# A change to a kernel

A Trainium2 kernel in raw Bass. Each change is traced through the code before it is run; then its result is given, and at the end why.

## The inputs

From the reference program:

~~~python
D_MODEL = 1024
BATCH = 1
SEQ = 256
DEPTH = 2
GRID_W = 64
CTX_LEN = 256
EPS = 1e-6
F32 = jnp.float32
MLA_HEADS = 4
MLA_Q_RANK = 256
MLA_KV_RANK = 128
MLA_NOPE = 64
MLA_ROPE = 32
MLA_V = 64
MLA_QK = MLA_NOPE + MLA_ROPE
Q_BLOCK = 128
ROPE_BASE = 10000.0
HG_HEADS = 4
HG_DK = 64
HG_DV = 64
ML_HEADS = 4
ML_DK = 64
ML_DV = 64
RT_HEADS = 4
RT_DK = 64
RT_DV = 64
CHUNK = 64
N_BRANCH = 4
BRANCH_W = 256
D_FF = 4 * D_MODEL
IN_SIZES = (
    MLA_Q_RANK, MLA_KV_RANK, MLA_ROPE,
    HG_HEADS * HG_DK, HG_HEADS * HG_DV, HG_HEADS * HG_DK, HG_HEADS * HG_DK, HG_HEADS * HG_DV,
    ML_HEADS * ML_DK, ML_HEADS * ML_DK, ML_HEADS * ML_DV, ML_HEADS * ML_DV, 4 * ML_HEADS,
    RT_HEADS * RT_DK, RT_HEADS * RT_DK, RT_HEADS * RT_DV, RT_HEADS * RT_DV,
    N_BRANCH * D_MODEL,
)
IN_WIDTH = sum(IN_SIZES)
kernel_name = 'hybrid_mla_hgrn2_mlstm_retention_dit'
~~~

The reference program's inputs, by name, type and shape:

~~~text
x: float32 [1, 256, 1024]
c: float32 [1, 1024]
ctx: float32 [1, 256, 1024]
c_ctx: float32 [1024]
w_mod: float32 [2, 1024, 6144]
b_mod: float32 [2, 6144]
norm1_g: float32 [2, 1024]
norm2_g: float32 [2, 1024]
w_in: float32 [2, 1024, 7856]
mla_qa_g: float32 [2, 256]
mla_kva_g: float32 [2, 128]
w_uq: float32 [2, 256, 384]
w_ukv: float32 [2, 128, 512]
mla_qn_g: float32 [2, 96]
mla_kn_g: float32 [2, 96]
hg_lb_raw: float32 [2, 256]
hg_norm_g: float32 [2, 64]
ml_gate_b: float32 [2, 16]
ml_norm_g: float32 [2, 64]
rt_decay_logit: float32 [2, 2, 4]
rt_norm_g: float32 [2, 64]
w_branch: float32 [2, 4, 256, 1024]
w_out: float32 [2, 1024, 1024]
w_ff1: float32 [2, 1024, 4096]
w_ff2: float32 [2, 4096, 1024]
~~~

## The kernel

This version passes the check below. Parts that the changes do not touch are left out, as marked.

~~~python
from contextlib import ExitStack
import concourse.bass as bass
from concourse import mybir
ALU = mybir.AluOpType
ACT = mybir.ActivationFunctionType
F32 = mybir.dt.float32
F32R = mybir.dt.float32r
BF16 = mybir.dt.bfloat16
U16 = mybir.dt.uint16
AX_X = mybir.AxisListType.X
P = 128
D = 1024
KD = D // P
# ... lines 14 to 43 left out
    def up(self, event):
        self.count += 1
        self.events[event] = self.count
        return self.sem, 1
    def at(self, event):
        return self.sem, self.reached.get(event, 1)
# ... lines 50 to 104 left out
            plan += [("in", l, n)] + extra(l, "in", n)
        plan += gate_blocks(l, HG)
        plan += [("in", l, "kv"), ("in", l, "ql")] + gate_blocks(l, ML, [0]) + [("up", l)]
        plan += gate_blocks(l, ML, [1, 2, 3])
        for n in (RT, MLA):
            plan += gate_blocks(l, n)
        plan += [("out", l, b) for b in range(4)]
        plan += [ff_block(l, 0), ff_block(l, 1)]
        for f in range(FF_STEPS):
            plan += ([ff_block(l, f + 2)] if f + 2 < FF_STEPS else []) + extra(l, "ff", f)
    return plan
PAR = {}
_at = 0
for _n, _w in (("g1", KD), ("g2", KD), ("bmod", 48), ("qa", 2), ("kva", 1), ("qn", 1), ("kn", 1), ("hgn", 1),
               ("mln", 1), ("rtn", 1), ("lb", 4), ("gb", 16), ("dec", 8)):
    PAR[_n] = (_at, _at + _w)
    _at += _w
NPAR = _at
TF = {}
_at = 0
for _n, _w in (("ident", 128), ("ones", 128), ("upto", 128), ("from", 128), ("rotm", 128),
               ("rotr", 128), ("eps", 1), ("sel", 32), ("sel16", 16)):
    TF[_n] = (_at, _at + _w)
    _at += _w
NTF = _at
TB = {"mf": (0, 512), "mb": (512, 1024), "qm": (1024, 1024 + 7 * 128)}
TB["pair"] = (1920, 1920 + 7 * 128)
NTB = 2816
NTR = 4 * 512 + 512
def build(nc, io, reached):
    with ExitStack() as ctx:
        def sb(name, cols, dt=F32):
            return ctx.enter_context(nc.sbuf_tensor(name, [P, cols], dt))
        signals = {}
        def signal(name):
            signals[name] = Signal(ctx.enter_context(nc.semaphore(name)), reached.get(name, {}))
            return signals[name]
        whi = [sb(f"whi{i}", KD * 256, F32R)[:, :] for i in range(2)]
        tf = sb("tf", NTF)
        tb = sb("tb", NTB, BF16)
        pair_mask = tb[:, TB["pair"][0]:TB["pair"][1]].bitcast(U16)
        par = sb("par", 2 * NPAR)
        SQ = sb("SQ", 2 * T)[:, :].rearrange("p (a t) -> p a t", a=2)
        RS = sb("RS", 2 * T)[:, :].rearrange("p (a t) -> p a t", a=2)
# ... lines 149 to 154 stand in the diff
        lden = sb("lden", 16)
        cs = sb("cs", KD * 2)
        wide = sb("wide", KD * 46)[:, :].rearrange("p (k c) -> p k c", k=KD)
        mrow = sb("mrow", 256)[:, :]
        modt = sb("modt", 2 * 96)
        coef = sb("coef", 2 * 32)
        lbt = sb("lbt", 16)
        small = sb("small", 256)
        sm = sb("sm", 64)
        with ExitStack() as shared:
            H, OUT, ACC, arena, X, ring = [shared.enter_context(nc.sbuf_tensor(name, [P, units * T], F32))
                                  for name, units in (("H", KD), ("OUT", 4), ("ACC", KD), ("arena", 45), ("X", KD),
                                                      ("ring", SLOTS * SLOT // T))]
        parts = ctx.enter_context(nc.sbuf_tensor("parts", [P, (3 * KD + 4 + 45 + SLOTS * SLOT // T) * T], F32R))
        X = X[:, :].rearrange("p (k t) -> p k t", k=KD)
        H = H[:, :].rearrange("p (k t) -> p k t", k=KD)
        ACC = ACC[:, :].rearrange("p (k t) -> p k t", k=KD)
        OUT = OUT[:, :].rearrange("p (n j t) -> p n j t", n=2, j=2)
        PS = [ctx.enter_context(nc.psum_tensor(f"ps{b}", [P, T], F32)) for b in range(ROTATING + 2)]
        def unit(i, n=1):
            return arena[:, i * T:(i + n) * T]
        def tab(name, rows=P):
            a, b = TF[name]
            return tf[0:rows, a:b]
        def tabb(name):
            a, b = TB[name]
            return tb[:, a:b]
        def prm(l, name, rows=P):
            a, b = PAR[name]
            return par[0:rows, l * NPAR + a:l * NPAR + b]
        csv = cs[:, :].rearrange("p (k s) -> p k s", k=KD)
        modv = modt[:, :].rearrange("p (l m s) -> p l m s", l=2, m=48)
        coefv = coef[:, :].rearrange("p (l w k s) -> p l w k s", l=2, w=2, k=KD)
        def conditions(k, i):
            return wide[:, k, 14 - 2 * i:46 - 2 * i]
        def first_block(i):
            return unit(4 * i, 4).rearrange("p (k c) -> p k c", k=KD)
        def part(i, n):
            return parts[:, i * T:(i + n) * T]
        HID_HI, HID_LO = [part(i, 16).rearrange("p (m t) -> p m t", m=16) for i in (20, 36)]
        H_HI, H_LO = [part(i, KD).rearrange("p (k t) -> p k t", k=KD) for i in (52, 12)]
        W_PARTS = [(part(60, 4), part(8, 4)), (part(0, 4), part(4, 4))]
        NR = unit(8, KD).rearrange("p (k t) -> p k t", k=KD)
        def ff_parts(l, f):
# ... lines 199 to 253 left out
        QL_SQ = [SQ[:, 1, :], RS[:, 0, :]]
# ... lines 255 to 273 left out
        s_sq = signal("squares")
        s_sum = signal("squares_summed")
        s_nrm = signal("normed")
# ... lines 277 to 339 left out
        for n, key in enumerate(plan):
            slot_count[n % SLOTS] += 16 * len(sources(key))
            ready.append(slot_count[n % SLOTS])
        def weights(pe, key, cols=None):
# ... lines 344 to 348 left out
        def read(eng, name):
            eng.wait_ge(*product.at(name))
            return bank_of(name)
        def freed(name, sig, event):
            new_frees[name] = (sig, event)
# ... lines 354 to 359 left out
        def _(pe):
            turn = [0]
            holder = {}
            def bank(name, fixed=None):
                b = ROTATING + fixed if fixed is not None else turn[0] % ROTATING
                turn[0] += fixed is None
                before = holder.get(b)
                if before is not None and frees:
                    sig, event = frees[before]
                    pe.wait_ge(*signals[sig].at(event))
                holder[b] = name
                new_banks[name] = b
                return PS[b]
            def dense(name, w, cols, rhs, kt, n, m=P):
                ps = bank(name)
# ... lines 375 to 384 left out
            def parted(key, l, part, j, x_hi, x_lo, n, first=None, m=P):
                w_hi, w_lo = split(l, part)
                ps = bank(key)
# ... lines 388 to 407 left out
            def proj(l, name, j):
# ... lines 409 to 411 left out
                if name in VALUES:
                    ps = bank(key)
# ... lines 414 to 419 left out
            def gate_products(l):
                new_last[("in", l, "mg")] = ("mgp", l)
                pe.wait_ge(*s_ml.at(("mg", l)))
                ps = bank(("mgp", l))
# ... lines 424 to 428 left out
            def gate_columns(l):
                pe.wait_ge(*s_pa.at(("mgc", l)))
                ps = bank(("mg", l, 0))
                for i in range(4):
                    last = pe.matmul(ps[:, i * 16:(i + 1) * 16], SG[0:32, 0, i * P:(i + 1) * P], tab("sel16", 32),
# ... lines 434 to 441 left out
            def modulation(key):
# ... lines 443 to 445 left out
                ps = bank(("mrow", pack), fixed=1) if i == 0 else PS[ROTATING + 1]
                modulate_rows(ps, w, i, i == 0, key == pack_end(pack)).then_inc(*product.up(key))
                new_last[key] = key
            def modulation_columns(pack):
                n = pack[2]
                pe.wait_ge(*s_row.at(("row", pack)))
                ps = bank(("mcol", pack))
                for j in range(2):
                    last = pe.matmul(ps[:, j * 2 * n:(j + 1) * 2 * n], mrow[:, j * P:(j + 1) * P], tab("sel")[:, 0:2 * n],
                                     start=True, stop=True)
                last.then_inc(*product.up(("mcol", pack)))
            def first_rows(i):
                if i == 0:
                    pe.wait_ge(*s_sil.at("wide"))
                ps = bank(("mrow", i), fixed=-2 + i % 2)
                for x in range(2):
                    pe.wait_ge(s_first[2 * i + x].sem, 16)
                    last = modulate_rows(ps, first_block(2 * i + x), x, x == 0, x == 1)
                last.then_inc(*product.up(("mrow", i)))
            def first_columns(i):
                pe.wait_ge(*s_row.at(("row", i)))
                ps = bank(("mcol", i), fixed=1)
                for j in range(2):
                    a = 256 * (i % 2) + j * P
                    last = pe.matmul(ps[:, 4 * j:4 * j + 4], SQ[:, 0, a:a + P], tab("sel")[:, 0:4], start=True, stop=True)
                last.then_inc(*product.up(("mcol", i)))
            def first_products(l):
                tiles = [(bank((name, l, j)), name, j) for name, j in FIRST_TILES]
                if l == 0:
                    first_columns(0)
                for k in range(KD):
                    pair = k // 2 + 1 if l == 0 and k % 2 == 0 and k // 2 + 1 < FIRST else None
                    if pair:
                        first_rows(pair)
                    pe.wait_ge(*s_h.at(("h", l, 0, k)))
                    for ps, name, j in tiles:
                        w_hi, w_lo = [w[:, k, j * P:(j + 1) * P] for w in split(l, ("in", name))]
                        if k % 4 == 0:
                            pe.wait_ge(*s_ml.at(("w", l, ("in", name), k // 4)))
                        pe.matmul(ps[:, :], w_hi, M_HI[:, k, :], start=(k == 0), stop=False)
                        pe.matmul(ps[:, :], w_lo, M_HI[:, k, :], start=False, stop=False)
                    if pair:
                        first_columns(pair)
                    pe.wait_ge(*s_hl.at(("ml", l, k)))
                    for ps, name, j in tiles:
                        w_hi = split(l, ("in", name))[0][:, k, j * P:(j + 1) * P]
                        last = pe.matmul(ps[:, :], w_hi, M_LO[:, k, :], start=False, stop=(k == KD - 1))
                        if k == KD - 1:
                            last.then_inc(*product.up((name, l, j)))
                            new_last[("in", l, name)] = (name, l, j)
            def norm_sum(l, w):
# ... lines 497 to 504 stand in the diff
                    last = pe.matmul(ps[0:m, s * P:(s + 1) * P], columns[:, s:s + 1].broadcast_to([P, m]),
                                     tab("ident"), start=True, stop=True)
                last.then_inc(*product.up(key))
            def merge(l, n, ms=range(KD)):
                nt = T if l == 0 else LAT
                last_round = 1 if l == 0 else 0
                for m in ms:
                    j, i = divmod(m, 2)
                    slot = weights(pe, ("gate", l, n, j))
                    wb = slot[:, 2048:2560].rearrange("p (k c) -> p k c", k=2)
                    parted(("gt", l, n, m), l, ("gate", n, j), i, M_HI, M_LO, nt)
                    if m == 0:
                        pe.wait_ge(*(s_oa.at(("copied", n, l, last_round)) if n == MLA else s_og.at(("og", n, l, last_round))))
                    dense(("br", l, n, m), wb, i * P, OUT[:, n % 2], 2, nt)
                    if i:
                        new_last[("gate", l, n, j)] = ("br", l, n, m)
                    else:
                        for key in extra(l, "gate", (n, j)):
                            modulation(key)
            def branch_turn(n, l, g):
                pe.wait_ge(*s_ov.at(("on", n, l, g)))
                ps = bank(("ot", n, l, g))
                for j in range(2):
                    for i in range(2):
                        last = pe.transpose(ps[:, (2 * j + i) * P:(2 * j + i + 1) * P],
                                            RS[:, g, (2 * i + j) * P:(2 * i + j + 1) * P], tab("ident"))
                last.then_inc(*product.up(("ot", n, l, g)))
            def hgrn_level(l, L):
                nch = 4 if l == 0 else 2
                if L == 0:
                    pe.wait_ge(*s_hd.at(("kf", l)))
                    q, k = QT, KT
                else:
                    q, k = QS[LEVELS.index(L) % 2], KT
                    if L > 1:
                        pe.wait_ge(*s_hd.at(("dec", l, L)))
                for c in range(nch):
                    if L and c % 2 == 0:
                        pe.wait_ge(*s_hm.at(("mask", l, L, c // 2)))
                    ps = bank(("hl", l, L, c))
                    w = 64 if 0 < L <= 32 else P
                    for h in range(HEADS):
                        for x in range(0, P, w):
                            t = slice(c * P + x, c * P + x + w)
                            last = pe.matmul(ps[x:x + w, h * P + x:h * P + x + w], k[:, h, t], q[:, h, t],
                                             start=True, stop=True)
                    last.then_inc(*product.up(("hl", l, L, c)))
            def hgrn_cross(l):
                nseg = 2 if l == 0 else 1
                pe.wait_ge(*s_hd.at(("dec", l, 128)))
                for j in range(2):
                    for d in range(2):
                        ps = bank(("h128", l, j, d))
# ... lines 558 to 568 left out
                for h in range(HEADS):
                    ps = bank(("h256", l, h))
# ... lines 571 to 574 left out
            def hgrn_values(l):
# ... lines 576 to 579 left out
                for g in range(rounds):
                    ps = bank(("o", HG, l, g), fixed=g)
                    for i in range(2):
                        for h in range(HEADS):
                            for step in range(done, done + steps):
                                j, k = divmod(step, KD)
                                if k == 0:
                                    pv = bank(("rv", l, j))
# ... lines 588 to 605 left out
            def mlstm_rows(l):
                pe.wait_ge(*s_lv.at(("before", l, 1, 3)))
                ps = bank(("lF", l))
                out = ps[:, 0:32].rearrange("p (s d h) -> p s d h", s=4, d=2)
                pe.matmul(ps[:, 0:32], tab("ones"), lbefore.rearrange("p s d h -> p (s d h)"), start=True, stop=False)
                pe.matmul(out[:, :, 0, :], tab("upto"), logf[:, :, 0, :], start=False, stop=False)
                last = pe.matmul(out[:, :, 1, :], tab("from"), logf[:, :, 1, :], start=False, stop=True)
                last.then_inc(*product.up(("lF", l)))
            def mlstm_turn(l):
                for r, src in enumerate((GP, FP)):
                    pe.wait_ge(*s_lv.at(("cols", l, r)))
                    ps = bank(("lT", l, r))
                    for s in range(4):
                        last = pe.transpose(ps[0:64, s * P:(s + 1) * P], src[:, s, :], tab("ident"))
                    last.then_inc(*product.up(("lT", l, r)))
            def scores3(key, l, k, q, h):
                r = 64 * (h % 2)
                for b in range(3 if l == 0 else 2):
                    ps = bank((key, l, h, b))
# ... lines 625 to 630 left out
            def mlstm(l):
                nt = T if l == 0 else LAT
                pe.wait_ge(*s_lv.at(("rows", l)))
                ps = bank(("lm", l))
                for s in range(nt // P):
                    last = pe.transpose(ps[:, s * 64:(s + 1) * 64], RS[0:64, 1, s * P:(s + 1) * P],
                                        tab("ident", 64)[:, 0:64])
                last.then_inc(*product.up(("lm", l)))
                for h in range(HEADS):
                    for d in range(2):
                        ps = bank(("lM", l, h, d))
                        one = tab("ident")[32 * d:32 * d + 4, 32 * d + h:32 * d + h + 1].broadcast_to([4, P])
                        pe.matmul(ps[:, 0:nt], one, RS[32 * d:32 * d + 4, 0, 0:nt],
# ... lines 644 to 649 left out
            def mlstm_values(l, h):
                for d in range(2):
                    ps = bank(("lo", l, h, d))
# ... lines 653 to 664 left out
            def retention_turn(l):
                pe.wait_ge(*s_pv.at(("rk", l, 1)))
                for x, src in enumerate((RQ, RK)):
                    ps = bank(("rr", l, x))
                    pe.matmul(ps[:, :].rearrange("p (j t) -> p j t", j=2), tab("rotr"), src[:, :, 0:LAT],
                              start=True, stop=True).then_inc(*product.up(("rr", l, x)))
            def retention(l):
                merge(l, ML, ML_FILL[0])
                pe.wait_ge(*s_rv.at(("rot", l, 1)))
                outs = [bank(("o", RT, l, g), fixed=g) for g in range(2 if l == 0 else 1)]
# ... lines 675 to 690 left out
            def mla_heads(l):
# ... lines 692 to 694 left out
                ps = bank(("kvs", l))
                for s in range(4):
                    last = pe.matmul(ps[:, s:s + 1], SQ[:, 0, s * P:(s + 1) * P], tab("ones")[:, 0:1],
# ... lines 698 to 700 left out
                ps = bank(("qls", l))
                for s in range(nq):
                    for j in range(2):
                        last = pe.matmul(ps[:, s:s + 1], QL_SQ[j][:, s * P:(s + 1) * P], tab("ones")[:, 0:1],
# ... lines 705 to 708 left out
                spread(("kvb", l), aroot[:, 0:4], 4)
                spread(("qlb", l), aroot[:, 4:8], nq)
# ... lines 711 to 715 left out
                for h in range(HEADS):
                    ps = bank(("ak", l, h))
                    pe.matmul(ps[0:64, :], w[:, h, 0, :], AKV, start=True, stop=True)\
                        .then_inc(*product.up(("ak", l, h)))
                for s in range(4):
                    ps = bank(("av", l, s))
# ... lines 722 to 725 left out
                for x in range(2):
                    n = nt if x == 0 else T
                    for h in range(HEADS):
                        pe.wait_ge(*s_aa.at(("hsq", l, x, h)))
                        ps = bank(("ahs", l, x, h))
                        pe.matmul(ps[0:QK, 0:n], tab("ones", QK)[:, 0:QK], AP_[h][0:QK, 0:n], start=True, stop=True)\
                            .then_inc(*product.up(("ahs", l, x, h)))
                merge(l, ML, [4])
            def mla_turn(l, x, j):
                src = (AQ, AK)[x]
                pe.wait_ge(*s_av.at(("hn", l, x, 2 * j + 1)))
                ps = bank(("ar", l, x, j))
                pe.matmul(ps[0:QK, :].rearrange("p (j t) -> p j t", j=2), tab("rotm", QK)[:, 0:QK],
                          src[0:QK, 2 * j:2 * j + 2, 0:LAT], start=True, stop=True)\
                    .then_inc(*product.up(("ar", l, x, j)))
            def mla_scores(l, h, g):
                if h + g == 0:
                    pe.wait_ge(*s_av.at(("rope", l, 1, 1)))
                for i in range(2):
                    q0 = g * LAT + i * P
                    k0 = 0 if g == 0 else LAT
                    ps = bank(("as", l, h, g, i))
                    pe.matmul(ps[:, 0:T - k0], AQ[0:QK, h, q0:q0 + P], AK[0:QK, h, k0:T], start=True, stop=True)\
                        .then_inc(*product.up(("as", l, h, g, i)))
            def mla_values(l, h, g, n):
                s0 = 0 if g == 0 else 2
                for i in range(2):
                    pe.wait_ge(*s_aa.at(("exp", l, h, g, i)))
                    ps = bank(("at", l, h, g, i))
                    for s in range(s0, 4):
                        last = pe.transpose(ps[:, s * P:(s + 1) * P], AP_[2 * (n % 2) + i][:, (s - s0) * P:(s - s0 + 1) * P],
                                            tab("ident"))
                    last.then_inc(*product.up(("at", l, h, g, i)))
            def mla_output(l, h, g, n):
                s0 = 0 if g == 0 else 2
                pe.wait_ge(*s_aa.at(("pt", l, h, g, 1)))
                ps = bank(("o", MLA, l, g), fixed=g) if h == 0 else PS[ROTATING + g]
# ... lines 763 to 765 left out
            def ff_multiply(l, f):
# ... lines 767 to 771 left out
                for j in range(width // P):
                    key = ff_product(l, f, j)
                    ps = bank(key)
# ... lines 775 to 784 left out
            def ff_first(l):
                nt = T if l == 0 else LAT
                tiles = [(f, j, bank(ff_product(l, f, j))) for f in range(2) for j in range(2)]
# ... lines 788 to 912 left out
                load(n)
                if plan[n][0] == "gate" and plan[n][2:] == (HG, 1):
                    l = plan[n][1]
                    sp.wait_ge(*product.at(("o", HG, l, 1 if l == 0 else 0)))
                    sp.wait_ge(*s_hd.at(("dec", l, 256)))
                    sp.dma_start(RTAB, io["tables_rt"]).then_inc(s_rtab.sem, 16)
                if plan[n] == ("in", 1, "hq"):
                    for i, ks in enumerate((slice(0, 6), slice(6, KD))):
                        sp.wait_ge(*s_x.at(("x", 0, 1, ks.stop - 1)))
                        sp.dma_start(io["spill"][:, ks], X[:, ks, 0:LAT]).then_inc(s_spill[i].sem, 16)
                if plan[n][0] == "gate" and plan[n][2:] == (RT, 2):
                    l = plan[n][1]
                    sp.wait_ge(*s_og.at(("og", RT, l, 1 if l == 0 else 0)))
                    if l:
                        for i in range(2):
                            sp.wait_ge(s_spill[i].sem, 16)
                    sp.dma_start(XR[:, :, 0:LAT] if l else XR, io["spill"] if l else io["x"]).then_inc(s_xr.sem, 16)
                if plan[n][0] == "up":
                    sp.wait_ge(*s_og.at(("og", HG, plan[n][1], 1 if plan[n][1] == 0 else 0)))
                    sp.dma_start(unit(27)[0:QK], io["tables_mla"]).then_inc(s_atab.sem, 16)
            sp.wait_ge(*s_x.at(("x", DEPTH - 1, 1, KD - 1)))
            sp.dma_start(io["out"], X[:, :, 0:LAT]).then_inc(s_out.sem, 16)
            sp.wait_ge(s_out.sem, 16)
        @block.scalar
        def _(act):
            def square(l, w, k):
                n = T if (w == 0 or l == 0) else LAT
                if l == 0 and w == 0 and k % 4 == 0:
                    act.wait_ge(s_input[k // 4].sem, 16)
                if l > 0 or w > 0:
                    act.wait_ge(*s_x.at(("x", l if w else l - 1, 0 if w else 1, k)))
                act.activation(ACC[:, k, 0:n], X[:, k, 0:n], ACT.Square, scale=D ** -0.5)\
                    .then_inc(*s_sq.up(("sq", l, w, k)))
            def norm(l, w):
                n = T if (w == 0 or l == 0) else LAT
                if w == 0 and l:
                    part_high(l, ("in", "hff"))
                    part_high(l, ("in", "hfb"))
                for k in range(KD) if w or l == 0 else [KD - 1]:
                    if w == 1 and k in (0, 2, 4):
                        part_high(l, ("out", 1 + k // 2))
                    square(l, w, k)
                    if w == 1 and k in (4, 6):
                        split_high(l, k // 2 - 2)
# ... lines 957 to 967 stand in the diff
                    part_high(l, ("in", "hfb"))
                high, raw = (H_HI, NR) if w else (M_HI, ACC)
                for k in range(KD):
                    act.wait_ge(*s_nrm.at(("n", l, w, k)))
                    for s in range(n // LAT):
                        a = slice(s * LAT, (s + 1) * LAT)
                        last = act.activation(high[:, k, a], raw[:, k, a], ACT.Identity, bias=shift[:, k, s:s + 1])
                    last.then_inc(*s_h.up(("h", l, w, k)))
                    if l == 0 and w == 0 and k % 2 == 0 and k // 2 + 1 < FIRST:
                        first_rows(k // 2 + 1)
            def first_rows(i):
                ps = read(act, ("mrow", i))
                freed(("mrow", i), "modulation_rows", ("row", i))
                if i >= 2:
                    act.wait_ge(*product.at(("mcol", i - 2)))
                act.activation(SQ[:, 0, 256 * (i % 2):256 * (i % 2) + 256], ps[:, 0:256], ACT.Copy)\
                    .then_inc(*s_row.up(("row", i)))
            def modulation_rows(pack):
                act.wait_ge(*product.at(pack_end(pack)))
                if PACKS.index(pack):
                    act.wait_ge(*product.at(("mcol", PACKS[PACKS.index(pack) - 1])))
                freed(("mrow", pack), "modulation_rows", ("row", pack))
                act.activation(mrow, PS[ROTATING + 1][:, 0:256], ACT.Copy).then_inc(*s_row.up(("row", pack)))
            def part_high(l, part):
                before = before_part(l, part) if part in PARTED else None
                if before:
                    act.wait_ge(*product.at(before))
                raw = weights(act, part_key(l, part))
                hi = high_of(part)
                a, b = IN_COLS[part[1]] if part[0] == "in" else (0, 256)
                h = KD * (b - a) // 2
                for x in range(2):
                    act.activation(hi[:, h * x:h * (x + 1)], raw[:, h * x:h * (x + 1)], ACT.Copy)\
                        .then_inc(*s_mh.up(("w", l, part, x)))
            def gate_high(l):
                raw = weights(act, ("in", l, "mg"))[:, 0:KD * 16].rearrange("p (k c) -> p k c", k=KD)
                act.activation(MG_W[:, :, 0:16], raw, ACT.Copy).then_inc(*s_mh.up(("mg", l)))
            def gate_rows(l):
                ps = read(act, ("mgp", l))
                freed(("mgp", l), "projected_scalar", ("mgc", l))
                act.activation(SG[0:32, 0, :], ps[0:32, :], ACT.Copy).then_inc(*s_pa.up(("mgc", l)))
            def merged_high(l, ks):
                nt = T if l == 0 else LAT
                for k in ks:
                    act.wait_ge(*s_ma.at(("acc", l, MLA, k)))
                    act.activation(A_HI[:, k, 0:nt], ACC[:, k, 0:nt], ACT.Copy).then_inc(*s_mh.up(("a", l, k)))
# ... lines 1014 to 1022 left out
            def hidden(l, m):
# ... lines 1024 to 1028 left out
                r = RS[:, m % 2, 0:nt]
# ... lines 1030 to 1034 left out
            def evac(l, name, j):
                nt = T if l == 0 else LAT
                key = (name, l, j)
                if name in ("hff", "hfb"):
                    ps = read(act, key)
                    r = 0 if name == "hff" else 64
                    for i in range(2):
                        src = ps[64 * i:64 * i + 64, :]
                        act.activation(KT[r:r + 64, 2 * j + i, :], src, ACT.Sigmoid, scale=-1.0)
# ... lines 1044 to 1076 left out
            def branch(n, l):
# ... lines 1078 to 1088 left out
                for g in rounds:
                    act.wait_ge(*s_ov.at(("sum", n, l, g)))
                    act.activation(broot[:, g, :], bsum[:, g, :], ACT.Sqrt, bias=tab("eps"), scale=1.0 / HD)\
# ... lines 1092 to 1106 left out
            def log_sigmoid_parts(a, b, src):
                act.activation(a, src, ACT.Abs).then_inc(*s_la.up(("ls", "abs", act_step[0])))
                act.wait_ge(*s_la.at(("ls", "abs", act_step[0])))
                act.activation(a, a, ACT.Exp, scale=-1.0).then_inc(*s_la.up(("ls", "exp", act_step[0])))
                act.wait_ge(*s_la.at(("ls", "exp", act_step[0])))
                last = act.activation(b, a, ACT.Ln, bias=1.0)
# ... lines 1113 to 1120 left out
            def mlstm(l):
# ... lines 1122 to 1125 left out
                act.activation(EMT[:, 0:nt // P, :], ps[:, 0:nt // 2].rearrange("p (s g) -> p s g", g=64), ACT.Exp,
                               scale=-1.0).then_inc(*s_la.up(("em", l)))
                for h in range(HEADS):
                    for d in range(2):
                        act.wait_ge(*s_lv.at(("dist", l, h, d)))
                        act.activation(LE[d][:, 0:nb, :], LE[d][:, 0:nb, :], ACT.Exp, scale=-1.0)\
# ... lines 1132 to 1138 left out
            def retention_decay(l, h):
# ... lines 1140 to 1144 left out
                for d, far in enumerate((RADF, RADB)):
                    act.activation(RD[h % 2][d], far, ACT.Exp, scale=lgam(l, d, h)).then_inc(*s_ra.up(("e", l, h, d)))
# ... lines 1147 to 1151 left out
            def mla_latents(l):
# ... lines 1153 to 1174 left out
                act.activation(aroot[:, 0:4], ps[:, 0:4], ACT.Sqrt, bias=tab("eps"), scale=1.0 / 128)\
# ... lines 1176 to 1178 left out
                act.activation(aroot[:, 4:4 + nt // P], ps[:, 0:nt // P], ACT.Sqrt, bias=tab("eps"), scale=1.0 / 256)\
                    .then_inc(*s_aa.up(("qlrt", l)))
            def mla_head_norms(l):
# ... lines 1182 to 1184 left out
                for x in range(2):
                    n = nt if x == 0 else T
                    for h in range(HEADS):
# ... lines 1188 to 1190 left out
                        act.activation(AP_[h][0:QK, 0:n], (AQ, AK)[x][0:QK, h, 0:n], ACT.Square, scale=QK ** -0.5)\
# ... lines 1192 to 1194 left out
                for x in range(2):
                    n = nt if x == 0 else T
                    for h in range(HEADS):
# ... lines 1198 to 1203 left out
                        act.activation(AP_[h][0:QK, 0:n], ps[0:QK, 0:n], ACT.Ln, bias=tab("eps", QK))\
                            .then_inc(*s_aa.up(("hln", l, x, h)))
                    for h in range(HEADS):
                        r = AP_[h][0:QK, 0:n]
                        act.wait_ge(*s_aa.at(("hln", l, x, h)))
                        act.activation(r, r, ACT.Exp, scale=-0.5).then_inc(*s_aa.up(("hrt", l, x, h)))
                merge(l, ML, [4])
            def mla_exp(l, h, g, n):
                w = T if g == 0 else LAT
                for i in range(2):
# ... lines 1214 to 1219 left out
                    act.activation(AP_[c][:, 0:w], ps[:, 0:w], ACT.Exp, bias=sm[:, 52 + c:53 + c], scale=QK ** -0.5,
# ... lines 1221 to 1276 left out
                branch(ML, l)
                part_high(l, ("gate", ML, 0))
                mla_latents(l)
                mla_head_norms(l)
                retention(l)
                branch(RT, l)
                work = work_of(l)
                mla_exp(l, *work[0], 0)
                for n, (h, g) in enumerate(work):
                    if n + 1 < len(work):
                        mla_exp(l, *work[n + 1], n + 1)
                    mla_turned(l, h, g, n)
                    merge(l, RT, rt_fill(l, n))
                for g in range(2 if l == 0 else 1):
                    ps = read(act, ("ot", MLA, l, g))
                    freed(("ot", MLA, l, g), "branch_raw", ("copied", MLA, l, g))
                    act.activation(OUT[:, MLA % 2, :, g * LAT:(g + 1) * LAT],
                                   ps[:, :].rearrange("p (j t) -> p j t", j=2), ACT.Copy)\
                        .then_inc(*s_oa.up(("copied", MLA, l, g)))
                merge(l, MLA)
                if l == 0:
                    modulation_rows(PACKS[2])
                merged_high(l, [KD - 2, KD - 1])
                norm(l, 1)
                split_high(l, 2)
                for f in range(FF_STEPS):
                    first = ff_block(l, f)[0] == "ff1"
                    if first:
                        hidden(l, 2 * ff_block(l, f)[2])
                    m = f - 3 * KD
                    if m > 0 and l + 1 < DEPTH:
                        square(l + 1, 0, m - 1)
                    if 0 < f and f + 2 < FF_STEPS:
                        split_high(l, f + 2)
                    if first:
                        hidden(l, 2 * ff_block(l, f)[2] + 1)
                    if f in FF_PACKS and l == 0:
                        modulation_rows(FF_PACKS[f])
        @block.vector
        def _(dve):
            def norm(l, w):
                n = T if (w == 0 or l == 0) else LAT
                for k in [KD - 1] if l or w else range(1, KD):
                    sum_square(l, w, k)
# ... lines 1321 to 1328 stand in the diff
                        first_modulation(k // 2)
# ... lines 1330 to 1336 stand in the diff
                        part_low(l, ("in", "hfb"))
                    if k:
                        input_low(l, w, k - 1)
                input_low(l, w, KD - 1)
            def input_low(l, w, k):
                n = T if (w == 0 or l == 0) else LAT
                raw, high, low = (NR, H_HI, H_LO) if w else (ACC, M_HI, M_LO)
                dve.wait_ge(*s_h.at(("h", l, w, k)))
                if l and not w:
                    dve.wait_ge(s_spill[k // 6].sem, 16)
                for s in range(n // LAT):
                    a = slice(s * LAT, (s + 1) * LAT)
                    last = dve.scalar_tensor_tensor(out=low[:, k, a], in0=raw[:, k, a],
                                                    scalar=modv[:, l, 24 * w + k, s:s + 1], in1=high[:, k, a],
                                                    op0=ALU.add, op1=ALU.subtract)
                last.then_inc(*s_hl.up((("ml", "hl")[w], l, k)))
            def sum_square(l, w, k):
                n = T if (w == 0 or l == 0) else LAT
                dve.wait_ge(*s_sq.at(("sq", l, w, k)))
                if k > 1:
                    dve.wait_ge(*s_sum.at(("sum", l, w, k - 1)))
                dve.tensor_tensor(ACC[:, 0, 0:n], ACC[:, 0, 0:n], ACC[:, k, 0:n], ALU.add)\
                    .then_inc(*s_sum.up(("sum", l, w, k)))
            def part_low(l, part):
                i = place[part_key(l, part)]
                raw = ring[:, (i % SLOTS) * SLOT:(i % SLOTS + 1) * SLOT]
                hi, lo = high_of(part), low_of(l, part)
                a, b = IN_COLS[part[1]] if part[0] == "in" else (0, 256)
                h = KD * (b - a) // 2
                for x in range(2):
                    c = slice(h * x, h * (x + 1))
                    dve.wait_ge(*s_mh.at(("w", l, part, x)))
                    dve.tensor_tensor(lo[:, c], raw[:, c], hi[:, c], ALU.subtract).then_inc(*s_ml.up(("w", l, part, x)))
            def gate_low(l):
                i = place[("in", l, "mg")]
                a = (i % SLOTS) * SLOT
                raw = ring[:, a:a + KD * 16].rearrange("p (k c) -> p k c", k=KD)
                dve.wait_ge(*s_mh.at(("mg", l)))
                dve.tensor_tensor(MG_W[:, :, 16:32], raw, MG_W[:, :, 0:16], ALU.subtract).then_inc(*s_ml.up(("mg", l)))
            def merged_low(l, ks):
                nt = T if l == 0 else LAT
                for k in ks:
                    dve.wait_ge(*s_mh.at(("a", l, k)))
                    dve.tensor_tensor(A_LO[:, k, 0:nt], ACC[:, k, 0:nt], A_HI[:, k, 0:nt], ALU.subtract)\
# ... lines 1381 to 1396 left out
            def first_modulation(i):
# ... lines 1398 to 1405 left out
                dve.scalar_tensor_tensor(out=coefv[:, 0, 0, k], in0=modv[:, 0, 8 + 2 * i:10 + 2 * i, :], scalar=1.0,
                                         in1=prm(0, "g1")[:, k].unsqueeze(2).broadcast_to([P, 2, 2]),
                                         op0=ALU.add, op1=ALU.mult).then_inc(*s_mod.up(("coef", 0, 0, i)))
                dve.wait_ge(*s_mod.at(("coef", 0, 0, i)))
            def modulation(pack):
# ... lines 1411 to 1418 left out
                for w, scale in ((0, 4), (1, 16)):
                    if (l or w) and b <= scale < b + n:
                        dve.wait_ge(*s_mod.at(pack))
                        if pack[1] + n < scale + 4:
                            continue
                        dve.scalar_tensor_tensor(out=coefv[:, l, w], in0=modv[:, l, 24 * w + 8:24 * w + 16, :], scalar=1.0,
                                                 in1=prm(l, ("g1", "g2")[w]).unsqueeze(2).broadcast_to([P, KD, 2]),
                                                 op0=ALU.add, op1=ALU.mult).then_inc(*s_mod.up(("coef", l, w)))
                        dve.wait_ge(*s_mod.at(("coef", l, w)))
            def evac(l, name, j):
# ... lines 1429 to 1443 left out
                elif name == "mk":
                    ps = read(dve, key)
                    last = dve.tensor_scalar(LK[:, j, :], ps[:, :], HD ** -0.5, None, ALU.mult)
# ... lines 1447 to 1454 left out
            def hgrn_gates(l):
# ... lines 1456 to 1460 left out
                for h in range(HEADS):
                    dve.tensor_scalar(KT[:, h, :], KT[:, h, :], oml[:, h:h + 1], None, ALU.mult)
                    last = dve.tensor_scalar(FT[:, h, :], FT[:, h, :], oml[:, h:h + 1], lb[:, h:h + 1], ALU.mult, ALU.add)
                last.then_inc(*s_hd.up(("kf", l)))
            def hgrn_place(l, L):
                if l == 0 and L == 1:
                    dve.wait_ge(s_masks.sem, 16)
                for c in range(4 if l == 0 else 2):
# ... lines 1469 to 1471 left out
                    if L == 0:
                        last = dve.tensor_tensor(PT[:, :, c, :], src, tab("ident").unsqueeze(1).broadcast_to([P, 4, P]),
                                                 ALU.mult)
# ... lines 1475 to 1481 left out
            def hgrn_decay0(l):
# ... lines 1483 to 1485 left out
                dve.tensor_tensor(QT[:, :, 0:nt], QT[:, :, 0:nt], FT[:, :, 0:nt], ALU.mult)\
                    .then_inc(*s_hd.up(("decq", l, 1)))
            def hgrn_decay(l, L):
# ... lines 1489 to 1499 left out
                def scale(a, rows, t0, t1, side):
# ... lines 1501 to 1504 left out
                    return dve.tensor_tensor(v, v, f, ALU.mult)
                fw, bw = slice(0, 64), slice(64, 128)
                nq = nt if L < 128 else LAT
                scale(QT, fw, 0, nq, 1)
                scale(QT, bw, 0, nq, 0).then_inc(*s_hd.up(("decq", l, 2 * L)))
                if L > 1:
                    dve.wait_ge(*s_hd.at(("decx" if l else "dec", l, L)))
                if L == 128:
                    scale(KT, fw, LAT, T, 0)
                    scale(KT, bw, LAT, T, 1).then_inc(*s_hd.up(("dec", l, 256)))
                    return
                f = F_AT[L].rearrange("p h (b two) -> p h b two", two=2)
                dve.tensor_tensor(F_AT[2 * L], f[:, :, :, 0], f[:, :, :, 1], ALU.mult).then_inc(*s_hd.up(("gate", l, 2 * L)))
                dve.wait_ge(*product.at(("hl", l, L, 3 if l == 0 else 1)))
                spans = [(0, T)] if l == 0 else [(0, LAT), (LAT, T)]
                for t0, t1 in spans:
                    scale(KT, fw, t0, t1, 0)
                    last = scale(KT, bw, t0, t1, 1)
                    last.then_inc(*s_hd.up((("dec", "decx")[t0 > 0], l, 2 * L)))
            def branch(n, l):
# ... lines 1525 to 1532 left out
                for g in rounds:
# ... lines 1534 to 1544 left out
                    dve.reciprocal(r, r).then_inc(*s_ov.up(("orc", n, l, g)))
# ... lines 1546 to 1548 left out
                    dve.tensor_tensor(RS[:, g, :].rearrange("p (x f) -> p x f", f=HD),
                                      src.rearrange("p (x f) -> p x f", f=HD),
                                      r.unsqueeze(2).broadcast_to([P, 8, HD]), ALU.mult)\
# ... lines 1552 to 1554 left out
                for g in rounds:
# ... lines 1556 to 1563 left out
                    for j in range(2):
                        last = dve.scalar_tensor_tensor(out=OUT[:, n % 2, j, a], in0=ps[:, j * 256:(j + 1) * 256],
                                                        scalar=gain, in1=gate[:, j, a], op0=ALU.mult, op1=ALU.mult)
                    last.then_inc(*s_og.up(("og", n, l, g)))
            def merge(l, n, ms=range(KD)):
                nt = T if l == 0 else LAT
                for m in ms:
# ... lines 1571 to 1576 left out
                    dve.tensor_tensor(ACC[:, m, 0:nt] if n == HG else g, ps[:, 0:nt], g, ALU.mult)\
# ... lines 1578 to 1610 left out
            def mlstm_rows(l):
# ... lines 1612 to 1617 left out
                dve.memset(RS[rows, 0, :], 0.0).then_inc(*s_lv.up(("mz", l)))
                dve.wait_ge(*s_lv.at(("mz", l)))
                b, f0 = SQ[32:36, 0, ::-1], SQ[0:4, 0, :]
                dve.tensor_tensor_scan(RS[32:36, 0, ::-1], b, b, 0.0, ALU.max, ALU.max)
                dve.tensor_tensor_scan(RS[0:4, 0, LAT:T], f0[:, LAT:T], f0[:, LAT:T], 0.0, ALU.max, ALU.max)\
                    .then_inc(*s_lv.up(("mc", l)))
                dve.wait_ge(*s_lv.at(("mc", l)))
                dve.tensor_tensor_scan(RS[0:4, 0, 0:LAT], f0[:, 0:LAT], f0[:, 0:LAT], RS[0:4, 0, T - 1:T],
# ... lines 1626 to 1629 left out
                dve.tensor_tensor(RS[rows, 1, :], ps[rows, :], RS[rows, 0, :], ALU.add).then_inc(*s_lv.up(("rows", l)))
            def mlstm(l):
                nt = T if l == 0 else LAT
                nb = 6 if l == 0 else 4
                for h in range(HEADS):
# ... lines 1635 to 1646 left out
                    for d in range(2):
                        dve.wait_ge(*s_lp.at(("mask", l, h, d)))
                        for b in range(nb // 2):
                            ps = read(dve, ("lqk", l, h, b))
                            e = LE[d][:, 2 * b:2 * b + 2, :]
                            last = dve.tensor_tensor(e, ps[:, :].rearrange("p (s t) -> p s t", s=2), e, ALU.mult)
# ... lines 1653 to 1656 left out
            def mlstm_out(l, h):
                n = 4 if l == 0 else 2
                for d in range(2):
# ... lines 1660 to 1667 left out
                    dve.scalar_tensor_tensor(out=t, in0=den, scalar=-1.0, in1=t, op0=ALU.mult, op1=ALU.max)\
                        .then_inc(*s_lv.up(("den", l, h, d)))
                    dve.wait_ge(*s_lv.at(("den", l, h, d)))
                    dve.reciprocal(t, t).then_inc(*s_lv.up(("rcp", l, h, d)))
# ... lines 1672 to 1678 left out
                    dve.tensor_tensor(out, o[:, :, 0:HD], t.unsqueeze(2).broadcast_to([P, n, HD]), ALU.mult)\
# ... lines 1680 to 1686 left out
            def retention_turn(l):
                for x, src in enumerate((RQ, RK)):
# ... lines 1689 to 1693 left out
                    dve.tensor_tensor(tmp, ps[:, :].rearrange("p (j t) -> p j t", j=2),
                                      RSIN.unsqueeze(1).broadcast_to([P, 2, LAT]), ALU.mult).then_inc(*s_rv.up(("sin", l, x)))
                    dve.tensor_tensor(v, v, RCOS.unsqueeze(1).broadcast_to([P, 2, LAT]), ALU.mult)\
# ... lines 1697 to 1700 left out
            def retention(l):
                for h in range(HEADS):
# ... lines 1703 to 1706 left out
                    for b in range(3 if l == 0 else 2):
                        ps = read(dve, ("rqk", l, h, b))
                        d = RD[h % 2][0][:, 512 * (b % 2):512 * (b % 2) + 512]
                        last = dve.scalar_tensor_tensor(out=RPTS[h % 2][:, 2 * b:2 * b + 2, :].rearrange("p s t -> p (s t)"),
                                                        in0=ps[:, :], scalar=HD ** -0.5, in1=d, op0=ALU.mult, op1=ALU.mult)
# ... lines 1712 to 1716 left out
            def mla_latents(l):
# ... lines 1718 to 1723 left out
                dve.reciprocal(aroot[:, 0:4 + nt // P], aroot[:, 0:4 + nt // P]).then_inc(*s_av.up(("rec", l)))
# ... lines 1725 to 1727 left out
                dve.scalar_tensor_tensor(out=AKV, in0=AKV, scalar=prm(l, "kva"), in1=ps[:, :],
                                         op0=ALU.mult, op1=ALU.mult).then_inc(*s_av.up(("kvn", l)))
                ps = read(dve, ("qlb", l))
                freed(("qlb", l), "mla_vector", ("qln", l))
                for j in range(2):
                    last = dve.scalar_tensor_tensor(out=AQL[:, j, 0:nt], in0=AQL[:, j, 0:nt], scalar=prm(l, "qa")[:, j:j + 1],
                                                    in1=ps[:, 0:nt], op0=ALU.mult, op1=ALU.mult)
# ... lines 1735 to 1747 left out
            def mla_head_norms(l):
                nt = T if l == 0 else LAT
                merge(l, ML, [2, 3])
                for x in range(2):
                    src = (AQ, AK)[x]
                    n = nt if x == 0 else T
                    for h in range(HEADS):
                        dve.wait_ge(*s_aa.at(("hrt", l, x, h)))
                        dve.scalar_tensor_tensor(out=src[0:QK, h, 0:n], in0=src[0:QK, h, 0:n],
                                                 scalar=prm(l, ("qn", "kn")[x], QK), in1=AP_[h][0:QK, 0:n],
                                                 op0=ALU.mult, op1=ALU.mult).then_inc(*s_av.up(("hn", l, x, h)))
                merge(l, ML, [4])
            def mla_turn(l, x, j):
# ... lines 1761 to 1766 left out
                dve.tensor_tensor(tmp, ps[0:QK, :].rearrange("p (j t) -> p j t", j=2),
                                  ASIN.unsqueeze(1).broadcast_to([QK, 2, LAT]), ALU.mult)\
                    .then_inc(*s_av.up(("sin", l, x, j)))
                dve.tensor_tensor(v, v, ACOS.unsqueeze(1).broadcast_to([QK, 2, LAT]), ALU.mult)\
# ... lines 1771 to 1774 left out
            def mla_max(l, h, g, n):
                w = T if g == 0 else LAT
                for i in range(2):
# ... lines 1778 to 1781 left out
                    dve.tensor_scalar(sm[:, 52 + c:53 + c], sm[:, 48 + c:49 + c], -(QK ** -0.5), None, ALU.mult)\
                        .then_inc(*s_av.up(("nmax", l, h, g, i)))
            def residual(l, product_key, event):
# ... lines 1785 to 1789 left out
                for s in range(nt // LAT):
                    a = slice(s * LAT, (s + 1) * LAT)
                    last = dve.scalar_tensor_tensor(out=X[:, m, a], in0=ps[:, a],
                                                    scalar=modv[:, l, 16 + 24 * w + m, s:s + 1], in1=x[:, m, a],
                                                    op0=ALU.mult, op1=ALU.add)
# ... lines 1795 to 1807 left out
            dve.tensor_scalar(lbt[:, 8:12], zero4, -1.0, 1.0, ALU.mult, ALU.add)
            dve.tensor_scalar(lbt[:, 12:16], lbt[:, 4:8], -1.0, 1.0, ALU.mult, ALU.add).then_inc(*s_mod.up("oml"))
# ... lines 1810 to 1902 left out
        def _(pool):
            def masks(l, L):
# ... lines 1905 to 1908 left out
                for g in range(nch // 2):
# ... lines 1910 to 1912 left out
                    pool.tensor_tensor(*v, m, ALU.mult).then_inc(*s_hm.up(("mask", l, L, g)))
            def merge(l, n, ms=range(KD)):
                nt = T if l == 0 else LAT
                for m in ms:
# ... lines 1917 to 1920 left out
                    pool.tensor_tensor(ACC[:, m, 0:nt], ACC[:, m, 0:nt], SG[:, MERGES.index((l, n, m)) % 3, 0:nt], ALU.add)\
                        .then_inc(*s_ma.up(("acc", l, n, m)))
            def hidden(l, m):
                nt = T if l == 0 else LAT
                r = RS[:, m % 2, 0:nt]
# ... lines 1926 to 1928 left out
                pool.tensor_tensor(SG[:, m % 3, 0:nt], r, r, ALU.mult).then_inc(*s_fp.up(("sq", l, m)))
            def mlstm(l):
                for h in range(HEADS):
                    for d in range(2):
# ... lines 1933 to 1935 left out
                        for b in parts:
                            e = LE[d][:, b:b + 2, :]
                            last = pool.tensor_tensor(e, e, m, ALU.mult)
# ... lines 1939 to 1948 left out
            def retention_decay(l, h):
                for d in range(2):
                    pool.wait_ge(*s_ra.at(("e", l, h, d)))
                    e = RD[h % 2][d]
                    pool.tensor_tensor(e[:, 0:512], e[:, 0:512], tabb(("mf", "mb")[d]), ALU.mult)\
# ... lines 1954 to 1978 left out
def tables():
# ... lines 1980 to 1987 left out
    put("ones", np.ones((P, P), f))
    put("upto", (p[:, None] <= p[None]).astype(f))
    put("from", (p[:, None] >= p[None]).astype(f))
    put("eps", np.full((P, 1), EPS, f))
# ... lines 1992 to 2100 left out
~~~

## The check

Each version is built for the chip and then run in the instruction-level simulator with its race detector on. The run must end, and the outputs must be finite and agree with the reference within bounds. A version can fail by a data race, a semaphore race, a deadlock, NaN or inf, wrong values, a read of memory that it has not written, or a refusal by the build. The simulator fills memory that was never written with NaN and refuses most reads of bytes that still belong to an earlier tile.

## Change 1, to the kernel above

~~~diff
--- before.py
+++ after.py
@@ -149,6 +149,7 @@
         SG = sb("SG", 3 * T)[:, :].rearrange("p (a t) -> p a t", a=3)
         zero4 = sb("zero4", 4)[:, :]
         aroot = sb("aroot", 8 + 32)
+        norm_root = aroot[:, 8:12]
         bsum = sb("bsum", 16)[:, :].rearrange("p (g x) -> p g x", g=2)
         broot = sb("broot", 16)[:, :].rearrange("p (g x) -> p g x", g=2)
         asum = sb("asum", 16)[:, :].rearrange("p (g x) -> p g x", g=2)
@@ -497,8 +498,11 @@
                 n = T if (w == 0 or l == 0) else LAT
                 ps = bank(("ss", l, w), fixed=0)
                 pe.wait_ge(*s_sum.at(("sum", l, w, KD - 1)))
-                last = pe.matmul(ps[:, 0:n], tab("ones"), ACC[:, 0, 0:n], start=True, stop=True)
+                for i in range(n // P):
+                    last = pe.matmul(ps[:, i:i + 1], ACC[:, 0, i * P:(i + 1) * P], tab("ones")[:, 0:1], start=True, stop=True)
                 last.then_inc(*product.up(("ss", l, w)))
+                pe.wait_ge(*s_sum.at(("recip", l, w)))
+                spread(("rs", l, w), norm_root, n // P)
             def spread(key, columns, nt, m=P):
                 ps = bank(key)
                 for s in range(nt):
@@ -957,11 +961,8 @@
                 if l == 0 and w == 0:
                     first_rows(0)
                 ps = read(act, ("ss", l, w))
-                freed(("ss", l, w), "squares", ("ln", l, w))
-                r = RS[:, 0, 0:n]
-                act.activation(r, ps[:, 0:n], ACT.Ln, bias=tab("eps")).then_inc(*s_sq.up(("ln", l, w)))
-                act.wait_ge(*s_sq.at(("ln", l, w)))
-                act.activation(r, r, ACT.Exp, scale=-0.5).then_inc(*s_sq.up(("rt", l, w)))
+                freed(("ss", l, w), "squares", ("rt", l, w))
+                act.activation(norm_root[:, 0:n // P], ps[:, 0:n // P], ACT.Sqrt, bias=tab("eps")).then_inc(*s_sq.up(("rt", l, w)))
                 shift = modv[:, l, 24 * w:24 * w + KD, :]
                 if l == 0 and w == 0:
                     part_high(l, ("in", "hff"))
@@ -1321,8 +1322,12 @@
                 if l == 0 and w == 0:
                     for i in range(2):
                         dve.wait_ge(s_input[i].sem, 16)
+                dve.wait_ge(*s_sq.at(("rt", l, w)))
+                dve.reciprocal(norm_root[:, 0:n // P], norm_root[:, 0:n // P]).then_inc(*s_sum.up(("recip", l, w)))
+                rs = read(dve, ("rs", l, w))
+                freed(("rs", l, w), "normed", ("n", l, w, KD - 1))
+                if l == 0 and w == 0:
                     first_modulation(0)
-                dve.wait_ge(*s_sq.at(("rt", l, w)))
                 raw = NR if w else ACC
                 for k in range(KD):
                     if l == 0 and w == 0 and k and k % 2 == 0:
@@ -1330,7 +1335,7 @@
                     for s in range(n // LAT):
                         a = slice(s * LAT, (s + 1) * LAT)
                         last = dve.scalar_tensor_tensor(out=raw[:, k, a], in0=X[:, k, a], scalar=coefv[:, l, w, k, s:s + 1],
-                                                        in1=RS[:, 0, a], op0=ALU.mult, op1=ALU.mult)
+                                                        in1=rs[:, a], op0=ALU.mult, op1=ALU.mult)
                     last.then_inc(*s_nrm.up(("n", l, w, k)))
                     if l == 0 and w == 0 and k == 1:
                         part_low(l, ("in", "hff"))
~~~

### Trace

1. Hunks in order.
 - Buffers: `norm_root = aroot[:, 8:12]`, a new name for four columns of `aroot`.
 - PE `norm_sum`: one ones-matmul becomes `n // P` matmuls of one column each into ("ss", l, w). Then comes a wait on ("recip", l, w) and `spread(("rs", l, w), ...)`, which calls `bank(key)` without `fixed`.
 - ACT `norm`: Ln and Exp into `RS[:, 0]` become one Sqrt into `norm_root`. The freeing event moves from "ln" to "rt".
 - DVE `norm`: the wait on "rt" moves up. An in-place reciprocal, a read of "rs" and its `freed` are added, and `first_modulation(0)` now follows them.
 - DVE multiply: `in1=RS[:, 0, a]` becomes `in1=rs[:, a]`, in PSUM.

2. Is the arithmetic right? `ps[:, i:i+1]` takes `ACC[:, 0, i*P:(i+1)*P]` as stationary and a column of ones as moving, so row p of column i is the sum over partitions for token 128i+p. With T = 512 there are four columns; with n = LAT = 256 there are two. The square carries `scale=D ** -0.5`, so the sum is the mean. Sqrt with eps, then reciprocal, gives the old `exp(-0.5 ln)`. `spread` multiplies the broadcast column by the identity: out[i, t] = col[t] on every partition. Values agree.

3. Are the operands legal? Sqrt reads PSUM and writes SBUF on ACT. The DVE multiply has `X` in SBUF and `rs` in PSUM, so one PSUM tensor input; the Trainium skill's PSUM page allows at most one. Each matmul output stays within one 2 KiB bank.

4. Who writes `norm_root` before each read? ACT writes under "rt"; DVE waits `s_sq.at(("rt", l, w))`, rewrites in place and increments ("recip", l, w); PE waits exactly that before `spread`. The next Sqrt comes a whole norm later, behind products that depend on "rs". Whether an unseen line uses `aroot[:, 8:40]` at the same time cannot be told; those lines are left out.

5. Does moving `first_modulation(0)` close a cycle? It needs ("mcol", 0), which PE issues from `first_columns(0)` inside `first_products`, after `norm_sum`. PE now stops in `norm_sum` for "recip". DVE gives "recip" before it enters `first_modulation(0)`, and `read(dve, ("rs", l, w))` needs only the spread. ACT does `first_rows(0)` before reading "ss", as before. No cycle here.

6. What does the extra `bank(("rs", l, w))` do to the rotation? The code is
 `b = ROTATING + fixed if fixed is not None else turn[0] % ROTATING` and `turn[0] += fixed is None`.
 `PS` holds `ROTATING + 2` tensors of [P, 512] fp32, one full bank each. PSUM has 8 banks, so ROTATING is at most 6; the constant itself is left out. With 6, fixed banks 0 and 1 are PS[6] and PS[7].
 `first_rows` uses `fixed=-2 + i % 2`, that is PS[4] for even i and PS[5] for odd i. These lie inside the rotating range, so they stay safe only while no rotating holder sits there for long.

7. Which banks do the tiles of `first_products(0)` get? FIRST_TILES is left out. The names prepared for it are "hff" and "hfb" (ACT `part_high`, DVE `part_low`), each 256 columns wide, hence j = 0, 1 and four tiles. `evac` agrees: it writes `KT[r:r + 64, 2 * j + i, :]` with i in 0, 1 for four heads.
 Before the change, `norm_sum(0, 0)` took only fixed bank 0, and `first_rows(0)` is fixed too, so no printed call had advanced `turn`. The tiles took turns 0 to 3: PS[0] to PS[3], leaving PS[4] and PS[5] to the mrow pairs. That layout is the only one in which four tiles miss both.
 After the change "rs" takes turn 0, PS[0]. The tiles take turns 1 to 4: PS[1], PS[2], PS[3], PS[4]. The last tile, taken as ("hfb", 0, 1), now holds PS[4]. Taking it waits at most for ("mrow", 0) to be copied, which ACT does; that step passes.

8. What happens when a later `first_rows` wants PS[4]? Run the k loop at l = 0.
 k = 0: pair = 1, `bank(("mrow", 1), fixed=-1)` gives PS[5]; free. The tiles get their k = 0 products.
 k = 1: no pair.
 k = 2: pair = 2, provided FIRST exceeds 2. DVE calls `first_modulation(k // 2)` for k = 2, 4, 6, and each fills `8 + 2 * i:10 + 2 * i` of the eight scale columns, so i runs 0 to 3 and FIRST is 4.
 Then `first_rows(2)` calls `bank(("mrow", 2), fixed=-2)`, which gives PS[4]. `holder.get(4)` is ("hfb", 0, 1), so PE executes `pe.wait_ge(*signals[sig].at(event))` for the event that frees that tile.

9. Can that event arrive? The tile is freed by its evacuation, which begins with `ps = read(act, key)`: a wait on `product.at(("hfb", 0, 1))`. That increment is `last.then_inc(*product.up((name, l, j)))` under `if k == KD - 1`, k = 7, in this same loop. PE stands at k = 2 and its queue is in order, so k = 7 is never issued. PE waits for ACT, ACT waits for PE. The exact line of the `freed` call for "hfb" is left out, but any event after the product has the same end.

10. Could the wait be absent or already met? It is skipped only when `frees` is empty, the recording pass, or when the holder is None. In the final build neither holds. The semaphore value comes from `reached` for the evacuation event, which is above anything reached by then. Nor does a race come first: the bank function inserts the wait before the matmul could overwrite the partial sum.

11. Remaining places. For l = 0, w = 1 and l = 1, the "rs" bank is freed by ("n", l, w, KD - 1), and four tiles plus "rs" fit in six banks; `first_products(1)` has no pair. "ss" is freed by "rt" after ACT has read it. These raise nothing.

12. Weighing. The reordering on DVE and the `norm_root` chain hold. The new rotating bank shifts the first projection tiles by one, so PS[4] is held by an open accumulation when `first_rows(2)` asks for it, and PE waits on its own later product on every schedule. The forecast depends on ROTATING = 6, four first tiles and no earlier rotating call, all inferred from printed lines. The run is expected to stop in a deadlock in the first layer's first projection.

Verdict before the run: it deadlocks (chance of passing: 8 in 100).

### Result

The version deadlocked.

~~~text
DeadlockException: Deadlock detected!
simulate(): machine quiescent with 21 timeline(s) still parked — deadlock:
  core 0 I-10309: parked on SemWait { wait: SyncWait { sync_type: semaphore, id: 100, ant_name: Some("product"), wait_mode: sem_ge_imm, wait_value: Some(7), wait_reg: None }, receive_overhead_ns: 4 }
  core 0 I-12137: parked on SemWait { wait: SyncWait { sync_type: semaphore, id: 100, ant_name: Some("product"), wait_mode: sem_ge_imm, wait_value: Some(8), wait_reg: None }, receive_overhead_ns: 7 }
  core 0 I-141: parked on SemWait { wait: SyncWait { sync_type: semaphore, id: 125, ant_name: Some("projected_scalar"), wait_mode: sem_ge_imm, wait_value: Some(4), wait_reg: None }, receive_overhead_ns: 12 }
[cut]
~~~

## Trying a fix

Steps 6 to 9 found it: ("rs", 0, 0) pushes ("hfb", 0, 1) into PS[4]. Counted in PE order, `product` 7 and 8 are likely ("mrow", 2) and ("mcol", 2), awaited by ACT and DVE; `projected_scalar` 4 is PE's wait for that tile's evacuation. The list is cut.

~~~diff
--- before.py
+++ after.py
@@ -503,7 +503,7 @@
                 last.then_inc(*product.up(("ss", l, w)))
                 pe.wait_ge(*s_sum.at(("recip", l, w)))
-                spread(("rs", l, w), norm_root, n // P)
-            def spread(key, columns, nt, m=P):
-                ps = bank(key)
+                spread(("rs", l, w), norm_root, n // P, fixed=0)
+            def spread(key, columns, nt, m=P, fixed=None):
+                ps = bank(key, fixed=fixed)
                 for s in range(nt):
                     last = pe.matmul(ps[0:m, s * P:(s + 1) * P], columns[:, s:s + 1].broadcast_to([P, m]),
~~~

With `fixed=0`, "rs" reuses the bank of "ss" after "rt" and leaves `turn` alone, so the four first tiles miss PS[4] and PS[5] again. First-layer modulation columns use fixed bank 1, and the next printed holder of bank 0 waits for the last "n". The default keeps other `spread` calls rotating. The risk left is an unseen use of `aroot[:, 8:12]` or a left-out line that relied on the old events; both look unlikely. Chance of passing: 87 in 100.

The patched version passed the check.

The run confirms that the patched version passes, with no second fault; it was not run on a chip. The patch cures the fault and gives up no part of the change: its wait for "rt" is already implied by "recip". The forecast's "First-layer modulation columns use fixed bank 1" holds for `first_columns`; `modulation_columns` calls `bank(("mcol", pack))`, which rotates. The waiting engines and the safety of `aroot` were guessed at left-out lines.

## Why change 1 failed

The rule is the code's: a bank's next user waits for its last holder's free event. A request must not wait, on an in-order engine, for an event that needs a later product of that same engine. Before the change no printed call had advanced `turn` before the tiles took their banks, which kept them clear of `first_rows`. A chip would hang too: these are semaphore waits in the program, and the Trainium skill's page "Debugging Trainium Hangs" names unsatisfiable waits as a cause.

The trace in hindsight. The forecast was right. Steps 6 to 9 decided it, and they hold. They rested on left-out lines, among them ROTATING = 6, four tiles with ("hfb", 0, 1) last, no earlier rotating call, and that tile's `freed` line. The result supports them. ACT probably parks in `first_rows(2)`, before the evacuation that step 9 describes; the cycle is the same. Step 4's doubt about unseen users of `aroot` is eased by the patched version, which keeps `norm_root` and passes in the simulator.

To carry over. When a change adds a rotating PSUM bank request ahead of accumulations that stay open, recount which bank each later tile gets, and check it against every bank request, fixed or rotating, issued before those accumulations end.
